# A change to a kernel

A Trainium2 kernel in raw Bass. Each change is traced through the code before it is run; then its result is given, and at the end why.

## The inputs

From the reference program:

~~~python
D_MODEL = 1024
BATCH = 1
SEQ = 256
DEPTH = 1
D_MIX = D_MODEL
EPS = 1e-6
NEG = -1e30
FORCE = 1e6
F_FLOOR = 1e-30
NSA_HEADS = 8
NSA_KV_GROUPS = 2
NSA_HD = 64
CMP_LEN = 32
CMP_STRIDE = 16
CMP_HID = 256
SEL_BLOCK = 64
SEL_TOPK = 16
SEL_QBLOCK = 32
WINDOW = 512
WIN_QBLOCK = 128
HG_HEADS = 4
HG_DK = 128
HG_DV = 128
HG_CHUNK = 64
D_FF = 2752
NSA_WIDTH = NSA_HEADS * NSA_HD
HG_WIDTH = HG_HEADS * HG_DV
KV_W = NSA_KV_GROUPS * NSA_HD
IN_SIZES = (NSA_WIDTH, KV_W, KV_W, KV_W, KV_W, KV_W, KV_W, NSA_HEADS * 3,
            HG_HEADS * HG_DK, HG_HEADS * HG_DK, HG_WIDTH, HG_WIDTH)
IN_COLS = sum(IN_SIZES)
IN_SPLITS = tuple(int(v) for v in np.cumsum(IN_SIZES)[:-1])
DEPTH_2 = 2
N_A = DEPTH_2 // 2
N_B = DEPTH_2 - N_A
PLE_DIM = 256
FOX_HEADS = 16
FOX_HEAD_DIM = D_MODEL // FOX_HEADS
FOX_IN = 3 * D_MODEL + FOX_HEADS
FOX_GATE_BIAS = 3.0
MLA_HEADS = 16
QK_NOPE_DIM = 128
QK_ROPE_DIM = 64
V_HEAD_DIM = 128
Q_LORA_RANK = 384
KV_LORA_RANK = 256
ROPE_THETA = 10000.0
def setup_inputs(seed=0):
    out = dict(first_inputs(seed))
    for name, value in second_inputs(seed + 1).items():
        if name != "x":
            out[name + "_2"] = value
    return out
def setup_inputs(seed=0):
    import zlib
    import numpy as np
    out = dict(_drawn_inputs(seed))
    spreads = {}
    factors = {'ffn1_norm': 5.764,
     'mix_norm': 4.595,
     'cmp_pos_k': 8.0,
     'cmp_pos_v': 22.148,
     'hgrn_out_norm': 7.341,
     'ffn2_norm': 8.0,
     'final_norm': 2.926,
     'ple_b_gate_2': 8.0,
     'fox_b_f_2': 44.448,
     'mla_q_norm_2': 8.0,
     'kv_norm_2': 8.0}
    for name, (base, spread) in spreads.items():
        noise = np.random.default_rng([zlib.crc32(name.encode()), seed]).standard_normal(out[name].shape)
        drawn = base * np.exp(spread * noise) if base else spread * noise
        out[name] = __import__('jax').numpy.asarray(drawn.astype(out[name].dtype))
    for name, factor in factors.items():
        out[name] = (out[name] * factor).astype(out[name].dtype)
    return out
~~~

## The kernel

This version passes the check below. Parts that the changes do not touch are left out, as marked.

~~~python
from contextlib import ExitStack
import numpy as np
import concourse.bass as bass
from concourse import mybir
F32 = mybir.dt.float32
F32R = mybir.dt.float32r
U32 = mybir.dt.uint32
ALU = mybir.AluOpType
ACTF = mybir.ActivationFunctionType
AX_X = mybir.AxisListType.X
P = 128
SEQ = 256
TB = SEQ // P
D = 1024
KD = D // P
# ... lines 16 to 19 left out
FF_TILES = 22
GU = KD * 2 * P
# ... lines 22 to 42 left out
CHUNK = 3072
RAW_SLOTS = 4
# ... lines 45 to 80 left out
        self.engine = engine
        self.seen = {}
    def wait_ge(self, sem, value):
        if value > self.seen.get(id(sem), 0):
            self.engine.wait_ge(sem, value)
            self.seen[id(sem)] = value
class Own:
    def __init__(self, line, sem):
        self.line, self.sem, self.n = line, sem, 0
# ... lines 90 to 97 left out
        self.name, self.source, self.cols, self.at = name, source, cols, at
        self.pieces = cuts if name == "mla_up" else list(zip(cuts, cuts[1:]))
        self.packed = False
        self.apart = name in ("fox_v", "hg_g") and at == 1
        self.slot = self.landed = self.pair = self.before = None
        self.hi_at = self.lo_at = None
def weight_stream(t):
# ... lines 105 to 125 left out
    chunks, first, place = [], {}, {}
    def take(name, i):
        n, _, cols = t[name].shape
# ... lines 129 to 147 left out
    for i, c in enumerate(chunks):
        c.slot = i % RAW_SLOTS
# ... lines 150 to 156 left out
        c.pair = len(paired) % 2
        c.before = paired[-2] if len(paired) >= 2 else None
        paired.append(i)
    order = [(i, j) for i in split for j in range(len(chunks[i].pieces))]
# ... lines 161 to 168 stand in the diff
            order.remove((apart, piece))
            order.insert(at + piece, (apart, piece))
    for c in chunks:
        c.hi_at, c.lo_at = ([0] * len(c.pieces) for _ in range(2))
    for n, (i, j) in enumerate(order):
        chunks[i].hi_at[j] = chunks[i].lo_at[j] = n + 1
# ... lines 175 to 177 left out
FFN = ("ffn_a", "ffn_b", "ffn_c", "ffn_d", "ffn_e", "ffn_f")
FFN_NORM = (1, 3, 4, 6, 8, 10)
# ... lines 180 to 185 stand in the diff
def build(nc, t, out):
    with ExitStack() as ctx:
        def sb(name, shape, dt=F32, on=ctx):
            return on.enter_context(nc.sbuf_tensor(name, shape, dt))
        def sem(name):
            return ctx.enter_context(nc.semaphore(name))
        pe, act, dve, pool, sp = (Line(e) for e in (nc.tensor, nc.scalar, nc.vector, nc.gpsimd, nc.sync))
        chunks, first, place = weight_stream(t)
        w_landed = [sem(f"w_landed_{i}") for i in range(RAW_SLOTS)]
        x_landed = [sem(f"x_landed_{b}") for b in range(TB)]
        gains_landed, ident_landed, const_landed, small_landed = (
            sem(n) for n in ("gains_landed", "ident_landed", "const_landed", "small_landed"))
        out_gain_landed, cmp_landed, kvq_landed, ple_landed, out_landed = (
            sem(n) for n in ("out_gain_landed", "cmp_landed", "kvq_landed", "ple_landed", "out_landed"))
        cum_out_landed, cum_in_landed = sem("cum_out_landed"), sem("cum_in_landed")
        w_hi_made, w_lo_made = sem("w_hi_made"), sem("w_lo_made")
        out_used = sem("out_used")
        acc_made, added, squared, rooted, normed, turned, xT_hi_made, xT_lo_made, x_scaled = (
# ... lines 204 to 213 stand in the diff
        xn = sb("xn", [P, TB, D])
        with ExitStack() as lent:
            lent_x = sb("lent_x", [P, 2 * KD * SEQ], on=lent)
        xT = sb("xT", [P, KD, 2, SEQ], F32R)
        xT_hi, xT_lo = xT[:, :, 0, :], xT[:, :, 1, :]
        gains = sb("gains", [P, 2 * D])
        const = sb("const", [P, N_CONST])
        sig = [sb(f"ff_silu{i}", [P, SEQ]) for i in range(2)]
        up_sum = sb("ff_up", [P, SEQ])
        with ExitStack() as lent:
            lent_h = sb("lent_h", [P, 4 * SEQ], on=lent)
        hT_hi = [sb(f"hT_hi{i}", [P, SEQ], F32R) for i in range(2)]
# ... lines 226 to 232 stand in the diff
        row_sums = sb("row_sums", [P, TB, 2])
        square_sums = sb("square_sums", [P, TB, 2])
        minus_mean = sb("minus_mean", [P, TB])
# ... lines 236 to 241 stand in the diff
            return const[0:rows, a:a + n]
        def bcast(ap, axis, shape):
            return ap.unsqueeze(axis).to_broadcast(shape)
        ident = cst("ident")
        def half_of(h):
            return slice(512 * h, 512 * (h + 1))
        def tok_of(b):
            return slice(b * P, (b + 1) * P)
        def downs_signalled(f):
            return sum(FF_TILES - n for n in HELD[:f])
        def freed(i, upto):
            c = chunks[i]
            at = c.at
            if c.name in FFN:
                f = FFN.index(c.name)
                if upto <= GU:
                    return gate_up_made, FF_TILES * f + at + 1
                if at < FF_TILES - HELD[f]:
                    return down_made, downs_signalled(f) + at + 1
                return acc_made, 4 * FFN_NORM[f]
            return {
                "hg_g": (mix_tile, 3), "nsa_a": (mix_tile, 7), "nsa_v": (mix_tile, 9),
                "hg_fq": (mix_tile, 11 + 2 * at), "hg_v": (mix_tile, 19 + 2 * at), "nsa_b": (mix_tile, 24),
                "nsa_c": (mix_tile, 26), "w_out1": (out_used, 1 + at), "w_out2": (acc_made, 8),
                "fox_f": (fox_tile, 4), "fox_v": (fox_tile, 3 + 2 * at), "fox_qk": (fox_tile, 11 + 2 * at),
                "fox_o1": (out_used, 3 + at), "fox_o2": (acc_made, 20),
                "ple0_p": (proj_made, 4), "ple0_g1": (out_used, 5 + at), "ple0_g2": (acc_made, 28),
                "kv_down1": (mla_tile, 2), "kv_down2": (mla_tile, 4), "mla_dq": (mla_tile, 6),
# ... lines 270 to 285 stand in the diff
            a, b = c.pieces[piece]
            if c.packed and b <= GU:
                units = raw[c.slot][:, a:b].rearrange("p (g u) -> p g u", u=P)[:, :, 0:64]
                return units, [w[c.pair][:, a // 2:b // 2].rearrange("p (g u) -> p g u", u=64) for w in (w_hi, w_lo)]
            if is_held(c, piece):
                return raw[c.slot][:, a:b], [w[:, c.at % 2, :] for w in (held_hi, held_lo)]
# ... lines 292 to 298 stand in the diff
            a, b = c.pieces[piece]
            act.wait_ge(w_landed[c.slot], c.landed)
            if is_held(c, piece):
                f = FFN.index(c.name)
# ... lines 303 to 313 stand in the diff
                act.wait_ge(acc_made, 4 * FFN_NORM[FFN.index(c.name) - 1])
# ... lines 315 to 321 stand in the diff
            c = chunks[i]
            dve.wait_ge(w_hi_made, c.hi_at[piece])
            src, (hi, lo) = split_views(c, piece)
            nc.vector.tensor_tensor(lo, src, hi.bitcast(F32), ALU.subtract).then_inc(w_lo_made, 1)
        def wait_split(line, i, a=0, b=CHUNK):
            c = chunks[i]
            for j, (p, q) in enumerate(c.pieces):
                if p < b and q > a:
                    line.wait_ge(w_lo_made, c.lo_at[j])
# ... lines 331 to 366 left out
        def pe_turn(n, src, pieces=range(4)):
            for p in pieces:
                b, half = piece_of(n, p)
                k0, bank = 4 * half, psum[4 + 2 * b + half]
                if n not in BY_BLOCKS:
                    pe_warm((10 if n else 12, 3, 2, 0)[p])
                pe.wait_ge(normed, 4 * n + p + 1)
                for i in range(4):
                    ins = nc.tensor.transpose(bank[:, i * P:(i + 1) * P], src[:, b, (k0 + i) * P:(k0 + i + 1) * P], ident)
                ins.then_inc(turned, 1)
        def pe_first(n, src, i, tiles):
            hi, lo = w_hi[chunks[i].pair], w_lo[chunks[i].pair]
            front, back = range(KD // 2), range(KD // 2, KD)
# ... lines 380 to 394 left out
            def products(signal=None):
                pe_turn(n, src, (0, 1, 2) if n else range(4))
                pe.wait_ge(xT_hi_made, 4 * n + front_pieces(n))
# ... lines 398 to 400 left out
                pe.wait_ge(xT_lo_made, 4 * n + front_pieces(n))
                of_low(front)
                pe.wait_ge(xT_hi_made, 4 * n + 4)
                of_high(back)
                pe.wait_ge(xT_lo_made, 4 * n + 4)
# ... lines 406 to 418 stand in the diff
        def hT_of(f, i):
            return i % 2 if i < FF_TILES - 2 or HELD[f] == 2 else 2 + i % 2
        def block_tokens(n, i, width, o, b, a_hi, a_lo):
# ... lines 422 to 426 left out
            for k in range(KD):
                pe.wait_ge(xT_hi_made, 4 * n + 2 * b + 1 + k // 4)
                c = slice(width * k, width * (k + 1))
                nc.tensor.matmul(o, a_hi[:, k, tok_of(b)], hi[:, c], start=(k == 0), stop=False)
                nc.tensor.matmul(o, a_hi[:, k, tok_of(b)], lo[:, c], start=False, stop=False)
            for k in range(KD):
                pe.wait_ge(xT_lo_made, 4 * n + 2 * b + 1 + k // 4)
                ins = nc.tensor.matmul(o, a_lo[:, k, tok_of(b)], hi[:, width * k:width * (k + 1)], start=False, stop=(k == KD - 1))
# ... lines 435 to 477 stand in the diff
                wait_split(pe, c, 0, GU)
                if i >= 3:
# ... lines 480 to 485 stand in the diff
                    feature_major(gate, hi, lo, lambda k: P * k, KD, xT_hi, xT_lo, range(KD)).then_inc(gate_up_made, 1)
                    return
                feature_major(gate, hi, lo, lambda k: 2 * P * k, KD, xT_hi, xT_lo, range(KD))
                feature_major(up, hi, lo, lambda k: 2 * P * k + P, KD, xT_hi, xT_lo, range(KD)).then_inc(gate_up_made, 1)
            def down(i, b, halves=(0, 1)):
                c, s = at + i, hT_of(f, i)
                wait_split(pe, c, GU, FF_COLS)
                pe.wait_ge(h_lo_made, FF_TILES * f + i + 1)
                r = slice(0, 64 if chunks[at + i].packed else P)
                if s >= 2:
                    hi, lo = held_hi[r, i % 2, :], held_lo[r, i % 2, :]
                else:
                    hi, lo = (w[chunks[c].pair][r, GU:FF_COLS] for w in (w_hi, w_lo))
                return [token_major(psum[2 * b + half][:, :], hi, lo, lambda j: 512 * half, 512, (0,),
# ... lines 500 to 506 stand in the diff
                    down(i - 1, 1)[1].then_inc(down_made, 1)
                elif i > held and HELD[f] > 2:
                    down(i - 1, 0)
            if HELD[f] == 2:
                down(FF_TILES - 2, 1)
                down(FF_TILES - 2, 0)
                for b in range(TB):
                    for ins in down(FF_TILES - 1, b):
                        ins.then_inc(acc_made, 1)
                return
            down(held, 1, (0,))
            for ins in down(FF_TILES - 1, 0):
                ins.then_inc(acc_made, 1)
# ... lines 520 to 524 left out
        def pe_out(names, a_hi, a_lo, k_tiles, per, signal=None, banks=(0, 1, 2, 3), by_blocks=False, begun=False,
# ... lines 526 to 531 left out
            for c, b in turns:
                i = todo[c]
                wait_split(pe, i)
                ks = list(range(c * per, min(c * per + per, k_tiles)))
# ... lines 536 to 557 left out
        def act_squares(n, src, mean, blocks=range(TB)):
# ... lines 559 to 580 left out
        def act_turn(n, pieces=range(4)):
            for p in pieces:
                hi, _, got = turned_views(n, p)
# ... lines 584 to 588 left out
        def behind_ffn(f):
# ... lines 590 to 594 left out
            late = {"ffn_d": 1, "ffn_f": 1}.get(FFN[f], 2)
            return [(nxt, 0), (nxt, 1)], [(nxt + 1, j) for j in range(late)]
        def act_ffn(f, aside=lambda: None, later=lambda: None):
            at, n0 = first[FFN[f]], FF_TILES * f
            def activate(i):
                s, z = i % 2, hT_of(f, i)
                gate = ff_banks(f, i)[0]
                r = slice(0, 64 if chunks[at + i].packed else P)
                if by_two_sums(f, i):
                    act.wait_ge(gate_summed, summed_tiles(f, i))
                    gate = sig[s][:, :]
                else:
                    act.wait_ge(gate_up_made, n0 + i + 1)
                if i >= 2:
                    act.wait_ge(h_lo_made, n0 + i - 1)
                nc.scalar.activation(sig[s][r, :], gate[r, :], ACTF.Silu).then_inc(silu_made, 1)
                act.wait_ge(h_made, n0 + i + 1)
                if z >= 2:
                    if f:
                        act.wait_ge(acc_made, 4 * FFN_NORM[f - 1])
# ... lines 615 to 625 stand in the diff
                split_hi(at + i + 1, 2)
                if i == 2:
# ... lines 628 to 638 stand in the diff
            for i, piece in late:
                split_hi(i, piece)
        def act_split(i, a=0, b=None):
            for piece in range(a, len(chunks[i].pieces) if b is None else b):
                split_hi(i, piece)
# ... lines 644 to 705 left out
        def dve_rms_blocks(n, apply, squares=lambda: None, second=lambda: None, scale=0.5, low_first=False):
            for b in range(TB):
                if b and low_first:
                    dve_lows(n, 0)
                dve_add(n, b, scale)
                if b and not low_first:
                    dve_lows(n, 0)
                elif not b:
                    squares()
                dve_mean(n, b, RMS_EPS)
                if b:
                    second()
                for half in range(2):
                    apply(n, b, half_of(half))
            dve_lows(n, 1)
# ... lines 721 to 723 left out
        def dve_ffn(f, aside=lambda: None, later=lambda: None):
            at, n0 = first[FFN[f]], FF_TILES * f
            def activate(i):
                s, z = i % 2, hT_of(f, i)
                gate, up = ff_banks(f, i)
                if by_two_sums(f, i):
                    dve.wait_ge(gate_up_made, n0 + i + 1)
                    nc.vector.tensor_reduce(sig[s][:, :], gate.rearrange("p (two s) -> p s two", two=2), AX_X, ALU.add).then_inc(gate_summed, 1)
                    m = dve_own.step(nc.vector.tensor_reduce(up_sum[:, :], up.rearrange("p (two s) -> p s two", two=2), AX_X, ALU.add))
                    dve_own.wait(m)
                    up = up_sum[:, :]
                dve.wait_ge(silu_made, n0 + i + 1)
                r = slice(0, 64 if chunks[at + i].packed else P)
                up = gate[64:P, :] if chunks[at + i].packed else up
                nc.vector.tensor_tensor(sig[s][r, :], sig[s][r, :], up, ALU.mult).then_inc(h_made, 1)
# ... lines 739 to 749 stand in the diff
                split_lo(at + i + 1, 2)
                if i == 2:
# ... lines 752 to 765 stand in the diff
                split_lo(i, piece)
# ... lines 767 to 771 left out
        var_made = sem("var_made")
        mix_tile, nsa_copied, hv_copied, gate_sig_made, gate_made_hg = (
            sem(n) for n in ("mix_tile", "nsa_copied", "hv_copied", "gate_sig_made", "hg_gate_made"))
        lb_diff_made, lb_exp_made, fk_sig_made, q_sig_made, q_made, floor_made, logs_made = (
            sem(n) for n in ("lb_diff_made", "lb_exp_made", "fk_sig_made", "q_sig_made", "q_made", "floor_made", "logs_made"))
        gates_sig_made, gates_made = sem("gates_sig_made"), sem("gates_made")
# ... lines 778 to 792 left out
        with ExitStack() as scope:
# ... lines 794 to 804 left out
            with ExitStack() as lent:
                mix_ahead = mt("ahead", [P, 2, GU], F32R, lent)
# ... lines 807 to 847 left out
        def pe_mixer():
# ... lines 849 to 901 left out
            def scores(k):
                qt, rows, _ = nsa_rows(k)
# ... lines 904 to 914 left out
            def values(h):
                g, p = h // 4, pT[h % 2]
                _, _, rows = nsa_rows(h)
# ... lines 918 to 1011 left out
        def act_mixer():
# ... lines 1013 to 1095 left out
            def value_hi(h):
                _, _, rows = nsa_rows(h)
# ... lines 1098 to 1103 left out
            def copy_cross(u):
                h, _ = units[u]
# ... lines 1106 to 1122 left out
            for k in range(STEPS + 2):
# ... lines 1124 to 1142 left out
                elif k == 4:
                    decays(3)
                elif k == STEPS:
# ... lines 1146 to 1151 stand in the diff
            dve.wait_ge(small_landed, 16)
            nc.vector.tensor_tensor(lb_diff, lb, lb, ALU.subtract).then_inc(lb_diff_made, 1)
# ... lines 1154 to 1162 left out
        def dve_mixer():
# ... lines 1164 to 1234 left out
            def right(h):
# ... lines 1236 to 1238 left out
                for l in range(8):
                    dst, src = runs(m[:, l, :], l)[:, :, 1, :], runs(v, l)[:, :, 1, :]
                    ins = nc.vector.tensor_tensor(dst, dst, src, ALU.mult)
                ins.then_inc(right_made, 1)
            def left(h):
                m, v = decayed[h], hk[:, h, :]
                dve.wait_ge(decays_made, h + 1)
                for l in range(8):
                    dst, src = runs(m[:, l, :], l)[:, :, 0, :], runs(v, l)[:, :, 0, :]
# ... lines 1248 to 1290 left out
            def value_lo(h):
                _, _, rows = nsa_rows(h)
# ... lines 1293 to 1323 left out
            for k in range(STEPS + 2):
# ... lines 1325 to 1356 left out
                    gated_weights(k)
                if k == 1:
# ... lines 1359 to 1364 stand in the diff
            def left(h):
                m, v = decayed[h], hk[:, h, :]
                pool.wait_ge(decays_made, h + 1)
                for l in range(8):
                    dst, src = runs(m[:, l, :], l)[:, :, 0, :], runs(v, l)[:, :, 0, :]
# ... lines 1370 to 1431 left out
        with ExitStack() as scope:
# ... lines 1433 to 1438 left out
            with ExitStack() as lent:
                fox_ahead = sb("fox_ahead", [P, 2, GU], F32R, lent)
# ... lines 1441 to 1452 left out
        def pe_fox():
# ... lines 1454 to 1502 left out
            def turn_pair(p):
                for j in range(2):
                    pe_turn_weights(fox_s[(2 * p + j) % 3], 2 * p + j)
            for p in range(N_PAIRS):
# ... lines 1507 to 1510 left out
                    pair_values(p - 1)
                if p + 1 < N_PAIRS:
# ... lines 1513 to 1518 stand in the diff
                    pe.wait_ge(fox_qk_made, 2 * N_PAIRS)
                elif (c, b) == (0, 1):
                    turn_pair(N_PAIRS - 1)
# ... lines 1522 to 1525 left out
        def act_first_values(i, b, tile):
            act.wait_ge(fox_tile, tile)
            nc.scalar.activation(xn[:, b, i * SEQ:(i + 1) * SEQ], psum[2 * b + i][:, 0:SEQ], ACTF.Copy).then_inc(fox_v_made, 1)
        def act_fox():
# ... lines 1530 to 1557 left out
            for p in range(N_PAIRS + 1):
# ... lines 1559 to 1571 left out
                if p >= 1:
                    act.wait_ge(att_valued, 2 * p)
                    nc.scalar.activation(fox_hi[:, p - 1, :], pair_bank(p - 1), ACTF.Copy).then_inc(att_hi, 2)
                if p + 1 < N_PAIRS:
                    act_split(first["fox_qk"] + p + 2, 2, 4)
# ... lines 1577 to 1582 stand in the diff
            dve_own.wait(dve_own.step(nc.vector.scalar_tensor_tensor(z_f[:, :], z_f[:, :], 0.0, spare[:, :], ALU.min, ALU.subtract)))
            dve.wait_ge(ones_made, 1)
# ... lines 1585 to 1601 left out
            for p in range(N_PAIRS + 1):
# ... lines 1603 to 1613 left out
                if p >= 1:
                    dve.wait_ge(att_hi, 2 * p)
                    nc.vector.tensor_tensor(fox_lo[:, p - 1, :], pair_bank(p - 1), fox_hi[:, p - 1, :].bitcast(F32),
                                            ALU.subtract).then_inc(att_lo, 2)
                if p + 1 < N_PAIRS:
                    dve_split(first["fox_qk"] + p + 2, 2, 4)
# ... lines 1620 to 1625 stand in the diff
            for h in range(FOX_H):
# ... lines 1627 to 1631 left out
        mla_tile, mla_copied, rope_made, k_rope_made = (sem(n) for n in ("mla_tile", "mla_copied", "rope_made", "k_rope_made"))
        lat_squared, lat_mean, lat_rooted, lat_made, lat_turned, lat_hi, lat_lo = (
            sem(n) for n in ("lat_squared", "lat_mean", "lat_rooted", "lat_made", "lat_turned", "lat_hi", "lat_lo"))
# ... lines 1635 to 1685 left out
        def pe_mla():
# ... lines 1687 to 1689 left out
            def turn_latent(j):
                n, _, _, _, bank = lat_views(j)
# ... lines 1692 to 1752 left out
            for h in range(MLA_H - 1):
# ... lines 1754 to 1760 left out
                if h % 2 == 0:
                    if p:
                        project_values(p, 0)
                        project_values(p, 1)
# ... lines 1765 to 1770 stand in the diff
                    pe.wait_ge(mla_copied, 3 * MLA_H - 2)
                elif c < 2 and (c, b) != (0, 0):
# ... lines 1773 to 1780 left out
        def act_latents(js):
            for j in js:
                src, dst, _, tile = latents[j]
# ... lines 1784 to 1786 left out
        def act_turned_latents(js):
            for j in js:
                _, hi, _, got, _ = lat_views(j)
                act.wait_ge(lat_turned, j + 1)
                nc.scalar.activation(hi, got, ACTF.Copy).then_inc(lat_hi, 1)
        def act_mla():
# ... lines 1793 to 1840 left out
            for i in range(3, 5):
# ... lines 1842 to 1847 stand in the diff
                nc.vector.tensor_scalar(lat_stat[:, j, 1:2], lat_stat[:, j, 0:1], 1.0 / latents[j][0].shape[-1], RMS_EPS,
                                        ALU.mult, ALU.add).then_inc(lat_mean, 1)
            for j in js:
                src, dst, gain, _ = latents[j]
                dve.wait_ge(lat_rooted, j + 1)
                dve.wait_ge(kvq_landed, 32)
                nc.vector.scalar_tensor_tensor(dst, src, lat_stat[:, j, 1:2], gain, ALU.mult, ALU.mult).then_inc(lat_made, 1)
        def dve_turned_latents(js):
            for j in js:
                _, hi, lo, got, _ = lat_views(j)
                dve.wait_ge(lat_hi, j + 1)
                nc.vector.tensor_tensor(lo, got, hi.bitcast(F32), ALU.subtract).then_inc(lat_lo, 1)
        def dve_mla():
# ... lines 1861 to 1910 left out
            for i in range(3, 5):
# ... lines 1912 to 1917 stand in the diff
                pool.wait_ge(lat_mean, j + 1)
                nc.gpsimd.tensor_tensor(rs, rs, expo[:, 0:1], ALU.pow).then_inc(lat_rooted, 1)
        proj_made, proj_kept, pT_hi_made, pT_lo_made, gate_made, gated = (
            sem(n) for n in ("proj_made", "proj_kept", "pT_hi_made", "pT_lo_made", "ple_gate_made", "ple_gated"))
        bias_hi_made, bias_lo_made = sem("ple_bias_hi_made"), sem("ple_bias_lo_made")
# ... lines 1923 to 1997 left out
            nc.vector.tensor_tensor(e["lo"][:, :, :], e["pT"][:, :, :], e["hi"][:, :, :].bitcast(F32), ALU.subtract).then_inc(pT_lo_made, 1)
# ... lines 1999 to 2017 left out
        def dve_ple_add(layer, n, b, halves=range(2)):
            e = ple[layer]
            for half in halves:
                c = half_of(half)
                dve.wait_ge(gate_made, 4 * layer + 2 * b + half + 1)
# ... lines 2023 to 2028 left out
        def sp_program():
            def load(i):
                c = chunks[i]
                left = i - RAW_SLOTS
                if left >= 0:
# ... lines 2034 to 2039 stand in the diff
                for i in range(a, b):
                    load(i)
            def load_gains(n):
                sp.wait_ge(normed, 4 * n)
                nc.sync.dma_start(gains[:, 0:2 * D], t["gains"][n:n + 1, :].to_broadcast([P, 2 * D])).then_inc(gains_landed, 16)
            nc.sync.dma_start(const[:, 0:P], t["const"][:, 0:P]).then_inc(ident_landed, 16)
            for b in range(TB):
                nc.sync.dma_start(x[:, b, :], t["x"][tok_of(b), :]).then_inc(x_landed[b], 16)
            nc.sync.dma_start(gains[:, 0:D], t["gains"][0:1, 0:D].to_broadcast([P, D])).then_inc(gains_landed, 16)
# ... lines 2049 to 2069 left out
            sp.wait_ge(neg_made, 1)
            nc.sync.dma_start(t["cum_scratch"], spare[:, :]).then_inc(cum_out_landed, 16)
            sp.wait_ge(cum_out_landed, 16)
            nc.sync.dma_start(k_cum[:, :], t["cum_scratch"].rearrange("h s -> (h s)").unsqueeze(0).to_broadcast(
                [P, FOX_H * SEQ])).then_inc(cum_in_landed, 16)
# ... lines 2075 to 2081 stand in the diff
            load_gains(7)
            loads(first["ple0_p"] + RAW_SLOTS + 2, first["ffn_e"] + RAW_SLOTS)
# ... lines 2084 to 2091 left out
            nc.sync.dma_start(ple[1]["z"][:, 0, :], t["gains"][15:16, 0:D].to_broadcast([P, D])).then_inc(ple_landed, 16)
# ... lines 2093 to 2114 left out
        def act_program():
# ... lines 2116 to 2129 left out
            act_turn(2, (0, 1))
            act_squares(2, x, False, (1,))
# ... lines 2132 to 2138 stand in the diff
            act_ffn(2, lambda: act_scale(3))
            act_squares(4, x, True, (0,))
# ... lines 2141 to 2148 left out
            act_squares(5, x, True, (1,))
            act_turn(5, (2, 3))
# ... lines 2151 to 2156 stand in the diff
            act_turn(7, (0, 1))
            act_ple_sigmoid(0, 1, (1,))
# ... lines 2159 to 2177 left out
        def dve_program():
            to_xn = lambda n, b, c: dve_rms_apply(n, b, c, xn)
            in_place = lambda n, b, c: dve_rms_apply(n, b, c, x)
# ... lines 2181 to 2193 left out
            dve_ffn(0, dve_lower_bound)
            dve_rms_blocks(1, to_xn, lambda: dve_split(place["hg_g", 1], 1), lambda: None)
# ... lines 2196 to 2203 stand in the diff
                if b:
                    dve_lows(4, 0)
# ... lines 2206 to 2213 left out
            dve_norm_blocks(5, add_fox)
            dve_lows(5, 1)
# ... lines 2216 to 2221 stand in the diff
            dve_norm_blocks(8, lambda b: add_block(8, b), rest_of(4))
            dve_split(first["mla_dq"], 0, 1)
# ... lines 2224 to 2263 left out
def ffn_chunks(w_gu, w_down):
# ... lines 2265 to 2270 left out
    down = np.concatenate([w_down, np.zeros((pad, D), np.float32)], 0).reshape(FF_TILES, P, D)
# ... lines 2272 to 2278 left out
def layouts(a):
# ... lines 2280 to 2290 left out
    nq, kc, vc, ks, vs, kw, vw, gl, hq, hf, hi, hg = (w[:, e - s:e] for e, s in zip(ends, sizes))
# ... lines 2292 to 2332 left out
    down = a["kv_w_down_2"]
    half = ROPE // 2
# ... lines 2335 to 2362 left out
~~~

## The check

Each version is built for the chip and then run in the instruction-level simulator with its race detector on. The run must end, and the outputs must be finite and agree with the reference within bounds. A version can fail by a data race, a semaphore race, a deadlock, NaN or inf, wrong values, a read of memory that it has not written, or a refusal by the build. The simulator fills memory that was never written with NaN and refuses most reads of bytes that still belong to an earlier tile.

## Change 1, to the kernel above

~~~diff
--- before.py
+++ after.py
@@ -161,8 +161,13 @@
     for name in FFN:
         at = first[name]
         down = (at, len(chunks[at].pieces) - 1)
-        order.remove(down)
-        order.insert(order.index((at + 1, 1)) + 1, down)
+        if FFN_INPUT[FFN.index(name)] not in BY_FIRST_BLOCK:
+            order.remove(down)
+            order.insert(order.index((at + 1, 1)) + 1, down)
+            continue
+        for i in (at, at + 1):
+            order.remove((i, 2))
+            order.insert(order.index((at + 2, 1)) + 1 + i - at, (i, 2))
     for apart, behind in ((place["hg_g", 1], first["nsa_a"]), (place["fox_v", 1], place["fox_f", 0])):
         at = order.index((behind, 0))
         for piece in range(2):
@@ -180,6 +185,7 @@
 BY_BLOCKS = (1, 2, 3, 4, 5, 6, 7, 8, 9, 10)
 FFN_INPUT = (0, 2, 3, 5, 7, 9)
 BY_FIRST_BLOCK = (2, 3, 5, 7, 9)
+TURNED_EARLY = (2, 5, 7, 9)
 PLE_NORM = (6, 10)
 PROJECTED = (0, 1, 6, 7)
 N_TURNED = 11
@@ -204,10 +210,13 @@
             sem(n) for n in ("acc_made", "added", "squared", "rooted", "normed", "turned", "xT_hi_made", "xT_lo_made",
                              "x_scaled"))
         minus_half_made, mean_made = sem("minus_half_made"), sem("mean_made")
-        gate_up_made, gate_summed, silu_made, h_made, h_hi_made, h_lo_made, down_made = (
-            sem(n) for n in ("gate_up_made", "gate_summed", "silu_made", "h_made", "h_hi_made", "h_lo_made", "down_made"))
+        gate_up_made, gate_summed, silu_made, h_made, h_turned, h_hi_made, h_lo_made, down_made = (
+            sem(n) for n in ("gate_up_made", "gate_summed", "silu_made", "h_made", "h_turned", "h_hi_made", "h_lo_made", "down_made"))
         act_own, dve_own = Own(act, sem("act_own")), Own(dve, sem("dve_own"))
-        raw = [sb(f"w_raw{i}", [P, CHUNK]) for i in range(RAW_SLOTS)]
+        with ExitStack() as lent:
+            raw_lo = sb("w_raw_lo", [P, RAW_SLOTS, CHUNK], F32R, lent)
+        raw_slots = sb("w_raw", [P, RAW_SLOTS, CHUNK])
+        raw = [raw_slots[:, i, :] for i in range(RAW_SLOTS)]
         w_hi = [sb(f"w_hi{i}", [P, CHUNK], F32R) for i in range(2)]
         w_lo = [sb(f"w_lo{i}", [P, CHUNK], F32R) for i in range(2)]
         x = sb("x", [P, TB, D])
@@ -226,7 +235,8 @@
         hT_lo = [sb(f"hT_lo{i}", [P, SEQ], F32R) for i in range(2)]
         with ExitStack() as held:
             sb("held_below", [P, HELD_AT // 4], on=held)
-            held_hi, held_lo = (sb(f"held_w_{n}", [P, 2, D], F32R, held) for n in ("hi", "lo"))
+            held_w = sb("held_w", [P, 2, 2 * D], F32R, held)
+            held_hi, held_lo = (held_w[:, n, :].rearrange("p (i d) -> p i d", i=2) for n in range(2))
             sb("held_between", [P, 776], on=held)
             hT_hi += [sb(f"held_hT_hi{i}", [P, SEQ], F32R, held) for i in range(2)]
             hT_lo += [sb(f"held_hT_lo{i}", [P, SEQ], F32R, held) for i in range(2)]
@@ -236,6 +246,8 @@
         rstd = sb("rstd", [P, TB])
         expo = sb("minus_half", [P, 1])
         small = sb("small", [P, 64])
+        with ExitStack() as lent:
+            third_ahead = sb("third_ahead", [P, 2, GU], F32R, lent)
         psum = [ctx.enter_context(nc.psum_tensor(f"bank{i}", [P, 512], F32)) for i in range(8)]
         def cst(name, rows=P):
             a, n = CONST_COLS[name]
@@ -270,16 +282,19 @@
                 "mla_up": (mla_tile, 13 + 7 * at), "mla_o1": (out_used, 7 + at), "mla_o2": (acc_made, 36),
                 "ple1_p": (proj_made, 8), "ple1_g1": (out_used, 12 + at), "ple1_g2": (acc_made, 44),
             }[c.name]
+        def in_pair(c):
+            return c.name in FFN and FFN_INPUT[FFN.index(c.name)] in BY_FIRST_BLOCK and c.at < 2
+        def pair_at(f, i):
+            return i if first[FFN[f]] % RAW_SLOTS < RAW_SLOTS - 1 else 1 - i
         def is_held(c, piece):
             return c.name in FFN and HELD[FFN.index(c.name)] > 2 and c.at >= FF_TILES - 2 and c.pieces[piece][0] >= GU
         def is_ahead(c, piece):
-            return c.name in ("ffn_b", "ffn_d", "ffn_e", "ffn_f") and c.at == 0 and c.pieces[piece][1] <= GU
-        def ahead_views(c):
-            if c.name == "ffn_b":
-                return [mix_ahead[:, i, :] for i in range(2)]
-            if c.name == "ffn_d":
-                return [fox_ahead[:, i, :] for i in range(2)]
-            return [w.rearrange("p i d -> p (i d)") for w in (held_hi, held_lo)]
+            return in_pair(c) and c.pieces[piece][1] <= GU
+        def pair_hi(f):
+            return {"ffn_b": mix_ahead, "ffn_c": third_ahead, "ffn_d": fox_ahead}[FFN[f]] if f < 4 else held_w
+        def pair_lo(f):
+            slots = sorted(chunks[first[FFN[f]] + i].slot for i in range(2))
+            return raw_lo[:, slots[0]:slots[1] + 1:slots[1] - slots[0], 0:GU]
         def apart_views(c):
             return [w.rearrange("p k s -> p (k s)") for w in ((oT_hi, oT_lo) if c.name == "hg_g" else (fox_hi, fox_lo))]
         def split_views(c, piece):
@@ -292,7 +307,8 @@
             if c.apart:
                 return raw[c.slot][:, a:b], [w[:, a:b] for w in apart_views(c)]
             if is_ahead(c, piece):
-                return raw[c.slot][:, a:b], [w[:, a:b] for w in ahead_views(c)]
+                f = FFN.index(c.name)
+                return raw[c.slot][:, a:b], [w[:, pair_at(f, c.at), a:b] for w in (pair_hi(f), pair_lo(f))]
             return raw[c.slot][:, a:b], [w[c.pair][:, a:b] for w in (w_hi, w_lo)]
         def split_hi(i, piece):
             c = chunks[i]
@@ -303,11 +319,13 @@
                 if f:
                     act.wait_ge(acc_made, 4 * FFN_NORM[f - 1])
                 if FFN_INPUT[f] in BY_FIRST_BLOCK:
-                    act.wait_ge(gate_up_made, FF_TILES * f + 1)
+                    act.wait_ge(gate_up_made, FF_TILES * f + 2)
             elif is_ahead(c, piece) and c.name == "ffn_b":
                 act.wait_ge(scored, HEADS)
                 act.wait_ge(away_made, HG)
                 act.wait_ge(gram_made, 2 * STEPS)
+            elif is_ahead(c, piece) and c.name == "ffn_c":
+                act.wait_ge(acc_made, 8)
             elif is_ahead(c, piece) and c.name == "ffn_d":
                 act.wait_ge(key_bias_made, FOX_H)
             elif is_ahead(c, piece):
@@ -315,7 +333,10 @@
                 if c.name == "ffn_f":
                     act.wait_ge(att_valued, A0 + MLA_H)
             elif c.before is not None:
-                act.wait_ge(*freed(c.before, b))
+                before = c.before
+                if b <= GU and in_pair(chunks[before]):
+                    before = chunks[before].before
+                act.wait_ge(*freed(before, b))
             src, (hi, _) = split_views(c, piece)
             nc.scalar.activation(hi, src, ACTF.Copy).then_inc(w_hi_made, 1)
         def split_lo(i, piece):
@@ -406,13 +427,13 @@
                 return of_low(back, signal)
             return products
         def by_two_sums(f, i):
-            return i < FF_TILES - 1 and (i > 0 or FFN_INPUT[f] in BY_FIRST_BLOCK)
+            return (2 if FFN_INPUT[f] in BY_FIRST_BLOCK else 1) <= i < FF_TILES - 1
         def summed_tiles(f, i):
             return sum(by_two_sums(g, j) for g in range(f + 1) for j in range(FF_TILES) if g < f or j <= i)
         def ff_banks(f, i):
             by_block = FFN_INPUT[f] in BY_FIRST_BLOCK
             if i == 0:
-                return (psum[0][:, :], psum[1][:, :]) if by_block else (psum[2][:, 0:SEQ], psum[3][:, SEQ:2 * SEQ])
+                return psum[2][:, 0:SEQ], psum[3][:, SEQ:2 * SEQ]
             at = 4 + 2 * ((i + by_block) % 2)
             width = SEQ if i == FF_TILES - 1 else 2 * SEQ
             return psum[at][:, 0:width], psum[at + 1][:, 0:width]
@@ -435,43 +456,33 @@
             return ins
         def pe_ffn(f, n, src):
             at = first[FFN[f]]
-            def first_products(b, j, ks):
-                if is_ahead(chunks[at], 0):
-                    hi, lo = ahead_views(chunks[at])
-                else:
-                    hi, lo = w_hi[chunks[at].pair], w_lo[chunks[at].pair]
-                wait_split(pe, at, 0, GU)
-                o = ff_banks(f, 0)[j]
-                both = o.rearrange("p (two s) -> p two s", two=2)[:, :, tok_of(b)]
-                for k in ks:
-                    pe.wait_ge(xT_lo_made, 4 * n + 2 * b + 1 + k // 4)
-                    w = slice((2 * k + j) * P, (2 * k + j + 1) * P)
-                    if k:
-                        nc.tensor.matmul(o[:, tok_of(b)], lo[:, w], xT[:, k, 0, tok_of(b)], start=False, stop=False)
-                    ins = nc.tensor.matmul(both, hi[:, w], xT[:, k, :, tok_of(b)], start=(k == 0), stop=(k == KD - 1))
-                    if k == 0:
-                        nc.tensor.matmul(o[:, tok_of(b)], lo[:, w], xT[:, k, 0, tok_of(b)], start=False, stop=False)
+            def first_pair(b):
+                hi, lo = pair_hi(f), pair_lo(f)
+                o = psum[b][:, :].rearrange("p (two u) -> p two u", two=2)
+                for half in range(2):
+                    ks = range(4 * half, 4 * half + 4)
+                    for i in range(2):
+                        wait_split(pe, at + i, 0, GU // 2 * (half + 1))
+                    unit = lambda k: slice(2 * P * k, 2 * P * (k + 1))
+                    pe.wait_ge(xT_hi_made, 4 * n + 2 * b + 1 + half)
+                    for k in ks:
+                        nc.tensor.matmul(o, xT_hi[:, k, tok_of(b)], hi[:, :, unit(k)], start=(k == 0), stop=False)
+                        nc.tensor.matmul(o, xT_hi[:, k, tok_of(b)], lo[:, :, unit(k)], start=False, stop=False)
+                    pe.wait_ge(xT_lo_made, 4 * n + 2 * b + 1 + half)
+                    for k in ks:
+                        ins = nc.tensor.matmul(o, xT_lo[:, k, tok_of(b)], hi[:, :, unit(k)], start=False, stop=(k == KD - 1))
                 return ins
+            def turn_pair():
+                for b in range(TB):
+                    pe.wait_ge(h_made, FF_TILES * f + b + 1)
+                    for i in range(2):
+                        ins = nc.tensor.transpose(psum[4][:, i * SEQ + b * P:i * SEQ + (b + 1) * P],
+                                                  sig[b][:, pair_at(f, i) * P:(pair_at(f, i) + 1) * P], ident)
+                ins.then_inc(h_turned, 1)
             def gate_up(i):
                 c = at + i
                 hi, lo = w_hi[chunks[c].pair], w_lo[chunks[c].pair]
                 gate, up = ff_banks(f, i)
-                if i == 0 and n in BY_FIRST_BLOCK:
-                    if n not in (2, 7):
-                        pe_turn(n, src, (0, 1))
-                    front, back = range(KD // 2), range(KD // 2, KD)
-                    first_products(0, 0, range(KD))
-                    first_products(0, 1, front)
-                    if n == 7:
-                        pe.wait_ge(gate_made, 4)
-                        for _ in range(6):
-                            nc.tensor.matmul(psum[3][:, 0:P], ident, ident, start=True, stop=True)
-                    pe_turn(n, src, (2,))
-                    first_products(0, 1, back)
-                    pe_turn(n, src, (3,))
-                    first_products(1, 0, range(KD))
-                    first_products(1, 1, range(KD)).then_inc(gate_up_made, 1)
-                    return
                 if i == 0:
                     pe_first(n, src, c, (gate, up))().then_inc(gate_up_made, 1)
                     return
@@ -480,6 +491,8 @@
                     pe.wait_ge(h_made, FF_TILES * f + i - 1)
                 if i < FF_TILES - 1:
                     feature_major_twice(gate, hi, lo, lambda k: 2 * P * k)
+                    if i == 2 and n in BY_FIRST_BLOCK:
+                        turn_pair()
                     feature_major_twice(up, hi, lo, lambda k: 2 * P * k + P).then_inc(gate_up_made, 1)
                     return
                 if chunks[c].packed:
@@ -500,7 +513,18 @@
                                     lambda k: hT_hi[s][r, :], lambda k: hT_lo[s][r, :], b, i == 0, i == FF_TILES - 1)
                         for half in halves]
             held = FF_TILES - HELD[f]
-            for i in range(FF_TILES):
+            if n in BY_FIRST_BLOCK:
+                if n not in TURNED_EARLY:
+                    pe_turn(n, src, (0, 1))
+                first_pair(0).then_inc(gate_up_made, 1)
+                pe_turn(n, src, (2, 3))
+                first_pair(1).then_inc(gate_up_made, 1)
+                gate_up(2)
+                down(0, 0)
+                down(0, 1)[1].then_inc(down_made, 1)
+                down(1, 0)
+                down(1, 1)[1].then_inc(down_made, 1)
+            for i in range(3 if n in BY_FIRST_BLOCK else 0, FF_TILES):
                 gate_up(i)
                 if 1 <= i <= held:
                     down(i - 1, 0)
@@ -615,11 +639,26 @@
                 elif i >= 2:
                     act.wait_ge(*freed(at + i - 2, FF_COLS))
                 nc.scalar.activation(hT_hi[z][r, :], sig[s][r, :], ACTF.Copy).then_inc(h_hi_made, 1)
+            def silu_of_block(b):
+                act.wait_ge(gate_up_made, n0 + b + 1)
+                nc.scalar.activation(sig[b].rearrange("p (two u) -> p two u", two=2),
+                                     psum[b][:, :].rearrange("p (two u) -> p two u", two=2)[:, :, 0:P], ACTF.Silu).then_inc(silu_made, 1)
             early, late = behind_ffn(f)
-            for i in range(FF_TILES - 1):
-                if i or FFN[f] != "ffn_c":
-                    split_hi(at + i + 1, 0)
-                    split_hi(at + i + 1, 1)
+            pair = FFN_INPUT[f] in BY_FIRST_BLOCK
+            if pair:
+                silu_of_block(0)
+                split_hi(at + 2, 0)
+                split_hi(at + 2, 1)
+                silu_of_block(1)
+                split_hi(at, 2)
+                split_hi(at + 1, 2)
+                act.wait_ge(h_turned, sum(n in BY_FIRST_BLOCK for n in FFN_INPUT[:f + 1]))
+                for i in range(2):
+                    nc.scalar.activation(hT_hi[i][:, :], psum[4][:, i * SEQ:(i + 1) * SEQ], ACTF.Copy).then_inc(h_hi_made, 1)
+                split_hi(at + 2, 2)
+            for i in range(2 if pair else 0, FF_TILES - 1):
+                split_hi(at + i + 1, 0)
+                split_hi(at + i + 1, 1)
                 if i == 0:
                     split_hi(at, len(chunks[at].pieces) - 1)
                 activate(i)
@@ -628,11 +667,6 @@
                     aside()
                 if i == 11:
                     later()
-            if FFN[f] == "ffn_b":
-                activate(FF_TILES - 1)
-                for i, piece in early:
-                    split_hi(i, piece)
-                return
             for i, piece in early:
                 split_hi(i, piece)
             activate(FF_TILES - 1)
@@ -739,11 +773,28 @@
                 dve.wait_ge(h_hi_made, n0 + i + 1)
                 nc.vector.tensor_tensor(hT_lo[z][r, :], sig[s][r, :], hT_hi[z][r, :].bitcast(F32),
                                         ALU.subtract).then_inc(h_lo_made, 1)
+            def up_of_block(b):
+                view = sig[b].rearrange("p (two u) -> p two u", two=2)
+                dve.wait_ge(silu_made, n0 + b + 1)
+                nc.vector.tensor_tensor(view, view, psum[b][:, :].rearrange("p (two u) -> p two u", two=2)[:, :, P:2 * P],
+                                        ALU.mult).then_inc(h_made, 1)
             early, late = behind_ffn(f)
-            for i in range(FF_TILES - 1):
-                if i or FFN[f] != "ffn_c":
-                    split_lo(at + i + 1, 0)
-                    split_lo(at + i + 1, 1)
+            pair = FFN_INPUT[f] in BY_FIRST_BLOCK
+            if pair:
+                up_of_block(0)
+                split_lo(at + 2, 0)
+                split_lo(at + 2, 1)
+                up_of_block(1)
+                split_lo(at, 2)
+                split_lo(at + 1, 2)
+                for i in range(2):
+                    dve.wait_ge(h_hi_made, n0 + i + 1)
+                    nc.vector.tensor_tensor(hT_lo[i][:, :], psum[4][:, i * SEQ:(i + 1) * SEQ], hT_hi[i][:, :].bitcast(F32),
+                                            ALU.subtract).then_inc(h_lo_made, 1)
+                split_lo(at + 2, 2)
+            for i in range(2 if pair else 0, FF_TILES - 1):
+                split_lo(at + i + 1, 0)
+                split_lo(at + i + 1, 1)
                 if i == 0:
                     split_lo(at, len(chunks[at].pieces) - 1)
                 activate(i)
@@ -752,14 +803,10 @@
                     aside()
                 if i == 11:
                     later()
-            if FFN[f] == "ffn_b":
-                activate(FF_TILES - 1)
-                split_lo(*early[0])
-                return
             for i, piece in early:
                 split_lo(i, piece)
             activate(FF_TILES - 1)
-            for i, piece in late[:{"ffn_a": 3, "ffn_c": 1, "ffn_e": 1}.get(FFN[f], len(late))]:
+            for i, piece in late[:{"ffn_a": 3, "ffn_b": 1, "ffn_c": 1, "ffn_e": 1}.get(FFN[f], len(late))]:
                 split_lo(i, piece)
         def dve_split(i, a=0, b=None):
             for piece in range(a, len(chunks[i].pieces) if b is None else b):
@@ -1146,6 +1193,7 @@
                     act_split(first["w_out1"] + 1, 1)
             act_split(first["w_out2"])
             act_split(first["ffn_b"], 0, 2)
+            act_split(first["ffn_b"] + 1, 0, 2)
         lb = small[:, 0:HG]
         lb_diff, lb_soft, lb_val, lb_rest = (lbt[:, i * HG:(i + 1) * HG] for i in range(4))
         def dve_lower_bound():
@@ -1359,6 +1407,7 @@
                     away(2)
             dve_split(first["w_out2"])
             dve_split(first["ffn_b"], 0, 2)
+            dve_split(first["ffn_b"] + 1, 0, 2)
         def pool_mixer():
             pool.wait_ge(mix_tile, 4)
             nc.gpsimd.memset(blocks[:, :, :, GROUPS * NB:N_CMP], 0.0).then_inc(pads_zeroed, 1)
@@ -1513,6 +1562,8 @@
                     project(p + 1, 1)
                     turn_pair(p)
             def rest(c, b, half):
+                if (c, b, half) == (2, 1, 1):
+                    pe_turn(5, x, (0, 1))
                 if half:
                     return
                 if (c, b) == (0, 0):
@@ -1577,6 +1628,7 @@
                     copy_projected(p + 1, 1)
             act_split(first["fox_o2"])
             act_split(first["ffn_d"], 0, 2)
+            act_split(first["ffn_d"] + 1, 0, 2)
         def dve_fox():
             dve_split(place["fox_v", 2])
             dve.wait_ge(log_made, 1)
@@ -1620,6 +1672,7 @@
             dve_split(first["fox_o1"] + 1, 1)
             dve_split(first["fox_o2"])
             dve_split(first["ffn_d"], 0, 2)
+            dve_split(first["ffn_d"] + 1, 0, 2)
         def pool_fox():
             nc.gpsimd.memset(ones[:, :], 1.0).then_inc(ones_made, 1)
             pool.wait_ge(const_landed, 16)
@@ -1765,6 +1818,8 @@
                     if p + 1 < MLA_H // 2:
                         project_keys(p + 1)
             def rest(c, b, half):
+                if (c, b, half) == (5, 1, 1):
+                    pe_turn(9, x, (0, 1))
                 if half:
                     return
                 if (c, b) == (0, 0):
@@ -1842,6 +1897,7 @@
                 act_split(first["mla_o1"] + i)
             act_split(first["mla_o2"])
             act_split(first["ffn_f"], 0, 2)
+            act_split(first["ffn_f"] + 1, 0, 2)
         def dve_latents(js):
             for j in js:
                 dve.wait_ge(lat_squared, j + 1)
@@ -1912,6 +1968,7 @@
                 dve_split(first["mla_o1"] + i)
             dve_split(first["mla_o2"])
             dve_split(first["ffn_f"], 0, 2)
+            dve_split(first["ffn_f"] + 1, 0, 2)
         def pool_mla():
             for j in range(2 * TB):
                 rs = lat_stat[:, j, 1:2]
@@ -2034,6 +2091,8 @@
                     if chunks[left].name == "cmp_w1":
                         sp.wait_ge(hid_tile, chunks[left].at + 1)
                     else:
+                        if in_pair(chunks[left]):
+                            sp.wait_ge(gate_up_made, FF_TILES * FFN.index(chunks[left].name) + 2)
                         wait_split(sp, left)
                 nc.sync.dma_start(raw[c.slot][:, 0:c.cols], c.source).then_inc(w_landed[c.slot], 16)
             def loads(a, b):
@@ -2075,7 +2134,7 @@
             loads(place["fox_v", 3] + RAW_SLOTS, first["ffn_d"] + RAW_SLOTS)
             loads(first["ffn_d"] + RAW_SLOTS, first["ffn_d"] + RAW_SLOTS + 2)
             load_gains(6)
-            sp.wait_ge(gate_up_made, FF_TILES * 3 + 1)
+            sp.wait_ge(gate_up_made, FF_TILES * 3 + 2)
             nc.sync.dma_start(ple[0]["pT"][:, :, :], t["pT"][0, :, :, :]).then_inc(ple_landed, 16)
             nc.sync.dma_start(ple[0]["z"][:, 0, :], t["gains"][14:15, 0:D].to_broadcast([P, D])).then_inc(ple_landed, 16)
             loads(first["ffn_d"] + RAW_SLOTS + 2, first["ple0_p"] + RAW_SLOTS + 2)
@@ -2132,7 +2191,6 @@
             act_turn(2, (2, 3))
             act_ffn(1)
             act_squares(3, x, False, (0,))
-            act_split(first["ffn_c"] + 1, 0, 2)
             act_turn(3, (0, 1))
             act_squares(3, x, False, (1,))
             act_turn(3, (2, 3))
@@ -2151,6 +2209,7 @@
             act_ffn(3, lambda: act_scale(5), lambda: act_ple_input(0))
             act_ple_gate(0)
             act_split(first["ffn_e"], 0, 2)
+            act_split(first["ffn_e"] + 1, 0, 2)
             act_ple_sigmoid(0, 0)
             act_squares(7, x, True, (0,))
             act_ple_sigmoid(0, 1, (0,))
@@ -2196,8 +2255,7 @@
             dve_mixer()
             dve_rms_blocks(2, to_xn, scale=1.0, low_first=True)
             dve_ffn(1)
-            dve_rms_blocks(3, in_place, lambda: dve_split(first["ffn_c"], 1, 2), lambda: dve_split(first["ffn_c"] + 1, 0, 1))
-            dve_split(first["ffn_c"] + 1, 1, 2)
+            dve_rms_blocks(3, in_place, lambda: dve_split(first["ffn_c"] + 1, 1, 2))
             dve_ffn(2)
             def add_and_lows(b):
                 add_block(4, b)
@@ -2216,6 +2274,7 @@
             dve_ffn(3, later=lambda: dve_ple_input(0))
             dve_ple_gate(0)
             dve_split(first["ffn_e"], 0, 2)
+            dve_split(first["ffn_e"] + 1, 0, 2)
             dve_norm_blocks(7, lambda b: add_gated(0, 7, b))
             dve_lows(7, 1)
             dve_ffn(4)
~~~

### Trace

1. Hunks in order.
- `order`: for `BY_FIRST_BLOCK` FFNs, pieces (at,2), (at+1,2) move behind (at+2,1); `hi_at`/`lo_at` follow.
- `TURNED_EARLY = (2, 5, 7, 9)`; new semaphore `h_turned`.
- `raw` becomes views of one fp32 tensor `w_raw`; `w_raw_lo` (F32R, same shape) is allocated in a `lent` scope just before it and so covers the same bytes.
- `held_w` replaces `held_w_hi`/`held_w_lo`; `third_ahead` [P,2,GU] is lent at the end of the allocations.
- `in_pair`, `pair_at`, `pair_hi`, `pair_lo`; `split_views` sends ahead pieces to `pair_hi` and to `raw_lo`.
- `split_hi`: held wait +1 becomes +2; `acc_made` 8 for ffn_c; `before` skips a pair chunk.
- `by_two_sums` starts at 2; `ff_banks(f,0)` loses the block case.
- `first_pair` (psum[0], psum[1]), `turn_pair` (psum[4], `sig`), new prologue of `pe_ffn`; the n==7 wait on `gate_made` goes.
- `act_ffn`, `dve_ffn`: pair prologues; ffn_b special endings removed.
- Extra splits of at+1 in mixer, fox, mla and before ffn_e; early `pe_turn(5)`, `pe_turn(9)`.
- SP: `gate_up_made` waits at 22f+2; ffn_c splits shifted in the programs.

2. Is the in-place low half ordered? GU = 2048. For an ahead piece `lo` is `raw_lo[:, slot, a:b]` and `src` is `raw[slot][:, a:b]`, one instruction, same elements. ACT reads `src` first and `dve.wait_ge(w_hi_made, c.hi_at[piece])` orders the overwrite. Slot mapping: first%4 = 3 gives slots 3, 0, sorted [0, 3], slice 0:4:3; `pair_at(f,0)` = 1 selects slot 3, chunk `at`. For first%4 = 1, slots [1, 2], `pair_at` is the identity. The mapping holds.

3. Names over those bytes. The DMA writes the slot as `w_raw`; DVE writes part of it as `w_raw_lo` while reading `w_raw`; PE reads `w_raw_lo[.., 0:GU]`, all written by DVE. Afterwards `split_hi(at, 2)` reads `w_raw[slot][2048:3072]`, bytes last written under `w_raw`. Each read finds bytes written under its own name, at byte granularity. Whether an fp32 DMA into bytes that a float32r matmul also reads is refused, the Trainium skill does not say.

4. Reload of a pair slot. `load(at+4)` waits `gate_up_made` 22f+2, raised by `first_pair(1)`'s last matmul; the Trainium skill, TensorE page, states matmuls complete in program order, so both blocks' reads of `lo` are done. `wait_split(sp, left)` then covers piece 2. `load(at+3)` has `left = at-1`, not a pair chunk. No cycle: `first_pair` needs only chunks at, at+1.

5. Split order against counts, ffn_c (f=2). ACT: end of `act_ffn(1)`: early (c,0), (c,1), activate(21), late (c+1,0), (c+1,1); then (c+2,0), (c+2,1), (c,2), (c+1,2), (c+2,2), loop i=2: (c+3,0), (c+3,1). `order`: (at,2) is inserted at index(at+2,1)+1, (at+1,2) at +2, which gives the same list. DVE: early two, `late[:1]` = (c+1,0), then (c+1,1) in `dve_rms_blocks(3)`. The sequences agree. For ffn_b, d, e, f the added `act_split`/`dve_split` of at+1 follow at directly.

6. Deadlock at ffn_c's ahead splits? ACT waits `acc_made` 8, raised by `w_out2`, long before. They precede activate(21) of ffn_b and need only `w_landed`; the load of c+1 waits on the split of chunk b+19, done earlier. These pieces no longer wait on `freed`.

7. `third_ahead`, 2·2048·4 = 16384 bytes per partition, lent over what is allocated next, the mixer scope. `acc_made` 8 follows the mixer. The held region sits `HELD_AT` above `hT_lo`; `third_ahead` begins right after `small`. Whether `held_w` or the held `hT` overlaps it depends on `HELD_AT` and `HELD`, which are left out. Pool's `memset(ones)` has no wait, and the place of `ones` is left out.

8. PSUM in the prologue. `first_pair(b)` opens one group over the whole of psum[b], 512 columns, `start` at k=0. `pe_turn` uses banks 4+2b+half. `gate_up(2)`: at = 4+2·((2+1)%2) = 6, banks 6 and 7, drained by the `xT_lo_made` 4n+3, 4n+4 waits in `first_pair(1)`. `turn_pair` writes psum[4], drained at 4n+1, between gate (6) and up (7). `down(0,0)` writes psum[0], psum[1] after `h_lo_made` 22f+1, which follows `h_hi_made`, `h_turned`, `h_made` 22f+2: both blocks were read by ACT and DVE.

9. Two readers on psum[4]? ACT issues two copies, columns 0:256 then 256:512, each `then_inc(h_hi_made, 1)`, back to back after one wait on `h_turned`. DVE, i=0: `dve.wait_ge(h_hi_made, n0 + 1)`, then reads `psum[4][:, 0:256]`. That wait is met when ACT's first copy completes; ACT's second copy, `psum[4][:, 256:512]`, all 128 partitions, has no wait on `h_lo_made` and DVE's first subtract has no wait on n0+2. DVE has by then issued (at+1,2)'s split and stands at this wait or arrives shortly after. The two reads of bank 4 are unordered. The Trainium skill, PSUM page, states that two engines on one bank and quadrant collide, read against read included and at disjoint columns too. This is a bank conflict, first at ffn_b (n=2).

10. Neighbours on psum[b]: `silu_of_block(b)` reads, then `up_of_block(b)` waits `silu_made` n0+b+1; ACT's other block is another bank. Ordered. `gate_up(3)` writes banks 4, 5 after `down(1,·)` waited `h_lo_made` 22f+2, past every read of psum[4].

11. `sig` reuse. activate(2) on DVE writes `sig[0]` by `tensor_reduce` after `gate_up_made` n0+3, raised after the transposes on PE. `silu_of_block(0)` writes `sig[0]` after the previous FFN's last read, through the norm chain. `summed_tiles` uses `by_two_sums` on both sides. `h_turned` counts 1 for f=1 up to 5 for f=5, one increment each.

12. `before` skip. Chunk at+2, b ≤ 2048: `before` = at, in pair, so the wait goes to at−2's `freed`; pair chunks never wrote those columns. Piece 2 of at+2 waits `down_made` for tile 0, raised in the prologue. For at+3 the same with at+1.

13. Removed wait `pe.wait_ge(gate_made, 4)` at n=7: `pe_turn(7,(2,3))` waits `normed` 31, which follows `dve_ple_add` for block 1 and its `gate_made` waits. `first_pair(0)` on psum[0] follows `xT_hi_made` 29, after block 0's gates. The bank map of the gates is left out, as are `piece_of` and the banks of `pe_out` at the early turns 5 and 9.

14. Weighing. Counts, order and slots close. The open fault is step 9: ACT's second copy and DVE's first subtract on psum[4] with nothing between them, present in each of the five pair FFNs. No printed line gives a refusal at build; the overlaps of step 7 rest on unseen lines and rank lower. The forecast is a PSUM bank conflict reported as a data race in ffn_b.

Verdict before the run: it fails with a data race (chance of passing: 33 in 100).

### Result

The version failed with a data race.

~~~text
PsumBankConflict: PSUM bank conflict (core 0): DVE READ(bank4) and the earlier Activation READ(bank4) both use PSUM bank 4, partitions 0-31, and nothing orders them: the earlier instruction is Activation instruction #356 and engine DVE is only synchronized with Activation instructions through #355.
Prior Instruction I-11527 : ACT Activation out=[dt.float32r@hT_hi1_set:[[256, 128], [1, 256]]] in=[dt.float32@bank4_set+256:[[512, 128], [1, 256]], 0, 1, 0] func=ActivationFunctionType.Copy  update:S[h_hi_made]++1
Current Instruction I-14352 : DVE TensorTensor wait:S[h_hi_made]>=23 out=[dt.float32r@hT_lo0_set:[[256, 128], [1, 256]]] in=[dt.float32@bank4_set:[[512, 128], [1, 256]], dt.float32@hT_hi0_set:[[256, 128], [1, 256]]] op=AluOpType.subtract  update:S[h_lo_made]++1
~~~

## Why change 1 failed

Another version passed the same check. Against the failing version:

~~~diff
--- before.py
+++ after.py
@@ -476,7 +476,7 @@
                 for b in range(TB):
                     pe.wait_ge(h_made, FF_TILES * f + b + 1)
                     for i in range(2):
-                        ins = nc.tensor.transpose(psum[4][:, i * SEQ + b * P:i * SEQ + (b + 1) * P],
+                        ins = nc.tensor.transpose(psum[4 + i][:, tok_of(b)],
                                                   sig[b][:, pair_at(f, i) * P:(pair_at(f, i) + 1) * P], ident)
                 ins.then_inc(h_turned, 1)
             def gate_up(i):
@@ -654,7 +654,7 @@
                 split_hi(at + 1, 2)
                 act.wait_ge(h_turned, sum(n in BY_FIRST_BLOCK for n in FFN_INPUT[:f + 1]))
                 for i in range(2):
-                    nc.scalar.activation(hT_hi[i][:, :], psum[4][:, i * SEQ:(i + 1) * SEQ], ACTF.Copy).then_inc(h_hi_made, 1)
+                    nc.scalar.activation(hT_hi[i][:, :], psum[4 + i][:, 0:SEQ], ACTF.Copy).then_inc(h_hi_made, 1)
                 split_hi(at + 2, 2)
             for i in range(2 if pair else 0, FF_TILES - 1):
                 split_hi(at + i + 1, 0)
@@ -789,7 +789,7 @@
                 split_lo(at + 1, 2)
                 for i in range(2):
                     dve.wait_ge(h_hi_made, n0 + i + 1)
-                    nc.vector.tensor_tensor(hT_lo[i][:, :], psum[4][:, i * SEQ:(i + 1) * SEQ], hT_hi[i][:, :].bitcast(F32),
+                    nc.vector.tensor_tensor(hT_lo[i][:, :], psum[4 + i][:, 0:SEQ], hT_hi[i][:, :].bitcast(F32),
                                             ALU.subtract).then_inc(h_lo_made, 1)
                 split_lo(at + 2, 2)
             for i in range(2 if pair else 0, FF_TILES - 1):
~~~

`turn_pair` transposes both tiles into `psum[4]`, at columns 0:256 and 256:512. After one wait on `h_turned`, ACT issues two copies back to back, each with `then_inc(h_hi_made, 1)`. For ffn_b, n0 = 22·1 = 22, so DVE's first subtract waits `h_hi_made` ≥ 23, the value in the message. The first copy meets that wait. DVE then reads `bank4_set` into `hT_lo0` (I-14352) while nothing orders it against ACT's second copy, which reads `bank4_set+256` into `hT_hi1` (I-11527, Activation #356; DVE is synchronized only through #355).

The rule comes from the Trainium skill, PSUM page, and agrees with the message: two engines on one bank and quadrant collide, read against read included, at disjoint columns too. A chip is harmed when the two reads overlap: that page reports error status 1004 and wrong data for colliding readers.

The repair moves tile i to `psum[4 + i]` in the transposes, the copies and the subtracts. DVE's read of each bank now waits `h_hi_made` at `n0 + i + 1`, the only ACT read of that bank, so the conflict is cured and not silenced. Bank 5 is free for the transposes through the `xT_lo_made` waits in `first_pair`, and `gate_up(3)` rewrites banks 4 and 5 only after `down(1, 0)` has waited for `h_lo_made` at 22f+2.

The trace in hindsight. Step 9 decided it, naming the pair, bank and FFN of the message; n0 + 1 = 23 matches. Step 1's "`by_two_sums` starts at 2" holds only for the `BY_FIRST_BLOCK` FFNs; for ffn_a it still starts at 1. Step 6 is false in saying that ffn_c's ahead splits precede activate(21) of ffn_b: (c,0) and (c,1) do, but (c+1,0) and (c+1,1) are in `late` and follow it, as step 5 lists. Neither slip touches the verdict. Steps 3, 7 and 13 rested on left-out lines or open rules. The passing version keeps `raw_lo`, `third_ahead`, the removed `gate_made` wait and the early turns, so these doubts close for the build and the simulator; on the chip, not run. The bank assignments of step 8 ("drained at 4n+1") assumed the unprinted `piece_of`.

To carry over. When several results are packed into column ranges of one PSUM bank and ACT and DVE read them as a pipeline, check that each engine's read waits for all of the other engine's reads of that bank still in flight, not just the one on its own columns, or give each result its own bank.
